# A change to a kernel

A Trainium2 kernel in Tile. Each change is traced through the code before it is run; then its result is given, and at the end why.

## The inputs

From the reference program:

~~~python
D_MODEL = 1024
BATCH = 1
SEQ = 1024
DEPTH = 2
HEAD_DIM = 64
D_MIX = D_MODEL
N_Q_HEADS = 8
N_KV_HEADS = 2
GQA_GROUP = N_Q_HEADS // N_KV_HEADS
ATTN_W = N_Q_HEADS * HEAD_DIM
KV_W = N_KV_HEADS * HEAD_DIM
N_SG_HEADS = 4
SG_W = N_SG_HEADS * HEAD_DIM
SG_CHUNK = 128
N_CONV_GROUPS = 4
CONV_W = N_CONV_GROUPS * HEAD_DIM
CONV_K = 3
D_FF = 2816
Q_BLOCK = 128
GRID_W = 64
ROPE_THETA = 10000.0
AXIS_DIM = HEAD_DIM // 2
EPS = 1e-6
PROJ_SPLITS = (ATTN_W, KV_W, KV_W, SG_W, SG_W, CONV_W, CONV_W, CONV_W)
PROJ_W = sum(PROJ_SPLITS)
kernel_name = "hybrid_parallel_heads_encoder"
_drawn_inputs = setup_inputs
def setup_inputs(seed: int = 0) -> dict:
    key = jax.random.key(seed)
    ks = jax.random.split(key, 16)
    f32 = jnp.float32
    nrm = lambda k, shape, s: jax.random.normal(k, shape, f32) * s
    res_scale = (2.0 * DEPTH) ** -0.5
    return {
        "x": jax.random.normal(ks[0], (BATCH, SEQ, D_MODEL), f32),
        "norm1_g": 1.0 + nrm(ks[1], (DEPTH, D_MODEL), 0.02),
        "w_in": nrm(ks[2], (DEPTH, D_MODEL, PROJ_W), D_MODEL ** -0.5),
        "q_norm_g": 1.0 + nrm(ks[3], (DEPTH, HEAD_DIM), 0.02),
        "k_norm_g": 1.0 + nrm(ks[4], (DEPTH, HEAD_DIM), 0.02),
        "sg_norm_g": 1.0 + nrm(ks[5], (DEPTH, SG_W), 0.02),
        "sg_w": nrm(ks[6], (DEPTH, N_SG_HEADS, SG_CHUNK, SG_CHUNK), 0.5 * SG_CHUNK ** -0.5),
        "sg_b": 1.0 + nrm(ks[7], (DEPTH, N_SG_HEADS, SG_CHUNK), 0.1),
        "conv_w": nrm(ks[8], (DEPTH, CONV_K, CONV_W), CONV_K ** -0.5),
        "w_out": nrm(ks[9], (DEPTH, D_MIX, D_MODEL), D_MIX ** -0.5 * res_scale),
        "norm2_g": 1.0 + nrm(ks[10], (DEPTH, D_MODEL), 0.02),
        "ffn_w_up": nrm(ks[11], (DEPTH, D_MODEL, 2 * D_FF), D_MODEL ** -0.5),
        "ffn_conv_w": nrm(ks[12], (DEPTH, CONV_K, 2 * D_FF), CONV_K ** -0.5),
        "ffn_w_down": nrm(ks[13], (DEPTH, D_FF, D_MODEL), D_FF ** -0.5 * res_scale),
    }
def setup_inputs(seed=0):
    import zlib
    import numpy as np
    out = dict(_drawn_inputs(seed))
    spreads = {}
    factors = {'norm1_g': 3.778,
     'q_norm_g': 32.478,
     'k_norm_g': 34.12,
     'sg_norm_g': 40.319,
     'norm2_g': 18.286,
     'sg_b': 4.008}
    for name, (base, spread) in spreads.items():
        noise = np.random.default_rng([zlib.crc32(name.encode()), seed]).standard_normal(out[name].shape)
        drawn = base * np.exp(spread * noise) if base else spread * noise
        out[name] = __import__('jax').numpy.asarray(drawn.astype(out[name].dtype))
    for name, factor in factors.items():
        out[name] = (out[name] * factor).astype(out[name].dtype)
    return out
~~~

## The kernel

This version passes the check below.

~~~python
from contextlib import ExitStack
import concourse.bass as bass
import concourse.tile as tile
from concourse import mybir
from concourse._compat import with_exitstack
from concourse.masks import make_identity
F32 = mybir.dt.float32
F32R = mybir.dt.float32r
AF = mybir.ActivationFunctionType
ALU = mybir.AluOpType
AX = mybir.AxisListType
P = 128
D = 1024
NT = 1024
NB = NT // P
KC = D // P
DFF = 2816
NFF = DFF // P
EPS = 1e-6
C_K, C_SU, C_CB, C_CC, C_CX = 512, 768, 1280, 1536, 1792
FILL = (4.0, 1.5, 3.0)
TAIL = 1
LAG = 2
SLOTS = (0, 1, 3, 4)
QSLOT = 5
CHUNKS = (2, 3, 3, 3)
DW = (("E3", "E4", "E8", "W3"), ("H4", "E3", "E4"), ("H2", "E8", "W3"), ("H4", "E3", "E4"))
DA = ("E0", "E1", "E2", "E5")
DRING = (
    "W1", "W4", "Z0", "Z1", "G0", "G2", "G3", "W2", "E6", "E7", "E9", "G6", "G7", "W0",
    "W5", "G4", "G1", "G5",
)
D_LO = "vpvp"
D_T = "p"
D_SUM = "vvvv"
D_FIN = "vvvvvvvv"
UPRING = ("E5", "E0", "E1", "E2", "E6", "E7", "E9", "G6", "G7")
GK = "W0"
assert 2 * sum(CHUNKS) == NFF
WO_RAW = ("E5", "G1", "G0", "W1")
WO_H = "aaaa"
WO_L = "vpvp"
PRE = 16.0
CW0 = ("E8", "E1", "W0")
KVLEAD = 1
SGB = 3
QT0 = KVLEAD + 7
CWE = ("p", "p")
class Trunk:
    def __init__(self, ctx, tc, ins, out):
        self.tc, self.nc, self.out = tc, tc.nc, out
        self.i = ins
        nc = self.nc
        self.sb = ctx.enter_context(tc.tile_pool(name="sb", bufs=1))
        self.sm = ctx.enter_context(tc.tile_pool(name="sm", bufs=1))
        self.ps = ctx.enter_context(
            tc.tile_pool(name="ps", bufs=2, space=bass.MemoryType.PSUM)
        )
        self.n = 0
        self.ident = self.sm.tile([P, P], F32, tag="ident", name="ident")
        make_identity(nc, self.ident)
        self.identr = self.sm.tile([P, P], F32R, tag="identr", name="identr")
        nc.vector.tensor_copy(self.identr, self.ident)
        self.mhalf = self.sm.tile([P, 8], F32, tag="mhalf", name="mhalf")
        nc.gpsimd.memset(self.mhalf, -0.5)
        self.accn = 0
        self.splitn = 0
    def name(self, s):
        self.n += 1
        return f"{s}_{self.n}"
    def slot(self, tag, shape, dt=F32):
        return self.sb.tile([P] + list(shape), dt, tag=tag, name=self.name(tag))
    def S(self, tag, shape=(1024,), dt=F32):
        return self.slot(tag, shape, dt)
    def small(self, tag, shape, dt=F32, bufs=2):
        return self.sm.tile(list(shape), dt, tag=tag, bufs=bufs, name=self.name(tag))
    def big(self, dt=F32):
        return self.ps.tile([P, 1024], dt, tag="big", bufs=2, name=self.name("big"))
    def acc(self, kind=None, dt=F32):
        if kind is None:
            kind = ("pa", "po", "pa", "pf")[self.accn % 4]
            self.accn += 1
        return self.ps.tile(
            [P, 512], dt, tag=kind, bufs=2 if kind == "pa" else 1, name=self.name(kind)
        )
    def copy(self, eng, out, in_):
        nc = self.nc
        if eng == "a":
            nc.scalar.activation(out, in_, AF.Copy)
        elif eng == "v":
            nc.vector.tensor_copy(out, in_)
        else:
            nc.gpsimd.tensor_scalar(
                out=out, in0=in_, scalar1=1.0, scalar2=1.0, op0=ALU.mult, op1=ALU.mult
            )
    def split(self, h, l, src, eh, el):
        self.copy(eh, h, src)
        e = self.nc.vector if el == "v" else self.nc.gpsimd
        e.tensor_tensor(out=l, in0=src, in1=h.bitcast(F32), op=ALU.subtract)
    def rstd(self, ss, n, width=1, tag=""):
        ms = self.small("ms" + tag, [P, width], bufs=2)
        self.nc.gpsimd.tensor_scalar(
            out=ms, in0=ss, scalar1=1.0 / n, scalar2=EPS, op0=ALU.mult, op1=ALU.add
        )
        r = self.small("rs" + tag, [P, width], bufs=3)
        self.nc.gpsimd.tensor_tensor(out=r, in0=ms, in1=self.mhalf[:, 0:width], op=ALU.pow)
        return r
    def mm3(self, out, lh, ll, rh, rl, start, stop):
        mm = self.nc.tensor.matmul
        mm(out, lh, rh, start=start, stop=False)
        mm(out, lh, rl, start=False, stop=False)
        mm(out, ll, rh, start=False, stop=stop)
    def wpiece(self, src, raw, h, l, eh="p", el="p"):
        sh = list(src.shape[1:])
        w = self.S(raw, sh)
        self.nc.sync.dma_start(w, src)
        th, tl = self.S(h, sh, F32R), self.S(l, sh, F32R)
        self.split(th, tl, w, eh, el)
        return th, tl
    def consts(self, L):
        nc, i = self.nc, self.i
        raw = self.S("W4", [2, P])
        nc.gpsimd.memset(raw, 0.0)
        fw = i["ffn_conv_w"][L]
        for k in range(2):
            nc.sync.dma_start(
                raw[44 * k : 44 * k + 44, 0, :], fw[k].rearrange("(m c) -> m c", c=P)
            )
        nc.sync.dma_start(raw[0:44, 1, :], fw[2].rearrange("(m c) -> m c", c=P))
        nc.sync.dma_start(
            raw[88:94, 0, :], i["conv_w"][L].rearrange("k (j c) -> (k j) c", c=P)
        )
        nc.sync.dma_start(raw[94:98, 0, :], i["sg_b"][L])
        pt = self.acc()
        for j in range(2):
            nc.tensor.transpose(pt[:, j * P : (j + 1) * P], raw[:, j, :], self.ident)
        cst = self.small("cst", [P, 172], bufs=1)
        nc.vector.tensor_copy(cst, pt[:, 0:172])
        self.cst = cst
        half = self.small("csth", [P, 3, 22], bufs=1)
        for k, o in enumerate((22, 66, 150)):
            nc.vector.tensor_scalar_mul(half[:, k, :], cst[:, o : o + 22], 0.5)
        self.csth = half
        gs = self.small("gs", [P, 384], bufs=1)
        nc.sync.dma_start(gs[:, 0:64], i["q_norm_g"][L].partition_broadcast(P))
        nc.sync.dma_start(gs[:, 64:128], i["k_norm_g"][L].partition_broadcast(P))
        nc.sync.dma_start(gs[:, 128:384], i["sg_norm_g"][L].partition_broadcast(P))
        self.gs = gs
    def fcw(self, m, k):
        if m >= NFF:
            return self.csth[:, k, m - NFF : m - NFF + 1]
        o = (0, 44, 128)[k] + m
        return self.cst[:, o : o + 1]
    def ropetabs(self):
        nc = self.nc
        cs = self.S("W4", [2, 8, 64])
        nc.sync.dma_start(cs[:, 0], self.i["cos_tab"].rearrange("(b p) c -> p b c", p=P))
        nc.sync.dma_start(cs[:, 1], self.i["sin_tab"].rearrange("(b p) c -> p b c", p=P))
        res = []
        for n, tag in ((0, "Z0"), (1, "Z1")):
            g = self.gs[:, n * 64 : n * 64 + 64]
            if n == 0:
                g2 = self.small("gq", [P, 64], bufs=1)
                nc.vector.tensor_scalar_mul(g2, g, 0.125)
                g = g2
            t = self.slot(tag, [2, 8, 64])
            nc.vector.tensor_tensor(
                out=t[:, 0], in0=cs[:, 0], in1=g.unsqueeze(1).to_broadcast([P, 8, 64]),
                op=ALU.mult,
            )
            gv = g.rearrange("p (x s f) -> p x s f", x=2, s=2)
            tv = t[:, 1].rearrange("p b (x s f) -> p b x s f", x=2, s=2)
            sv = cs[:, 1].rearrange("p b (x s f) -> p b x s f", x=2, s=2)
            for x in range(2):
                for s in range(2):
                    nc.vector.tensor_tensor(
                        out=tv[:, :, x, s, :],
                        in0=sv[:, :, x, s, :],
                        in1=gv[:, x, 1 - s, :].unsqueeze(1).to_broadcast([P, 8, 16]),
                        op=ALU.mult,
                    )
            res.append(t)
        self.qtab, self.ktab = res
    def load_g(self, g, tag):
        t = self.slot(tag, [D])
        self.nc.sync.dma_start(t, g.partition_broadcast(P))
        return t
    def alloc_hT(self):
        tags = [p[hl] for hl in range(2) for p in self.hreg]
        return [self.slot(t, [KC, 512], F32R) for t in tags]
    def norm_a(self, b, xt, g, tags):
        nc = self.nc
        xs = self.S(tags[b % 2])
        ss = self.small("ss", [P, 1], bufs=4)
        nc.scalar.activation(xs, xt, AF.Square, accum_out=ss)
        r = self.rstd(ss, D, tag="x")
        nc.vector.scalar_tensor_tensor(
            out=xs, in0=xt, scalar=r, in1=g, op0=ALU.mult, op1=ALU.mult
        )
        return xs
    def norm_b(self, b, xs, hT):
        nc = self.nc
        pt = self.big()
        for k in range(KC):
            nc.tensor.transpose(
                pt[:, k * P : (k + 1) * P], xs[:, k * P : (k + 1) * P], self.ident
            )
        h, l = hT[b // 4], hT[2 + b // 4]
        s = slice((b % 4) * P, (b % 4 + 1) * P)
        pv = pt.rearrange("p (k t) -> p k t", k=KC)
        self.nc.scalar.activation(h[:, :, s], pv, AF.Copy)
        nc.vector.tensor_tensor(
            out=l[:, :, s], in0=pv, in1=h[:, :, s].bitcast(F32), op=ALU.subtract
        )
    def hblk(self, hT, b, k):
        s = slice((b % 4) * P, (b % 4 + 1) * P)
        return hT[b // 4][:, k, s], hT[2 + b // 4][:, k, s]
    def tok_mm(self, acc, hT, b, W, kper):
        for k in range(KC):
            lh, ll = self.hblk(hT, b, k)
            wh, wl = W[k // kper]
            self.mm3(acc, lh, ll, wh[:, k % kper, :], wl[:, k % kper, :], k == 0, k == KC - 1)
    def chan_mm_steps(self, acc, hT, half, W):
        wh, wl = W
        mm = self.nc.tensor.matmul
        for k in range(KC):
            h, l = hT[half][:, k, :], hT[2 + half][:, k, :]
            for j, (a, b) in enumerate(((wh, h), (wh, l), (wl, h))):
                mm(acc, a[:, k, :], b, start=k + j == 0, stop=k == KC - 1 and j == 2)
                if k < KC - 1 or j < 2:
                    yield
    def chan_mm(self, acc, hT, half, W):
        wh, wl = W
        for k in range(KC):
            self.mm3(
                acc, wh[:, k, :], wl[:, k, :], hT[half][:, k, :], hT[2 + half][:, k, :],
                k == 0, k == KC - 1,
            )
    def w_cols(self, L, c0, n):
        return self.i["w_in"][L][:, c0 : c0 + n].rearrange("(k p) c -> p k c", p=P)
    def load_wsv(self, L, js=range(4)):
        v = self.w_cols(L, C_SU, 512)
        raws = ("E8", "E9", "G6", "W0") if L == 0 else ("E8", "E9", "E8", "E9")
        for j in js:
            self.wsv[j] = self.wpiece(
                v[:, 2 * j : 2 * j + 2, :], raws[j], f"E{j}", f"E{4 + j}",
                *(("a", "v") if L == 0 and j % 2 == 0 else ("p", "p")),
            )
    def susv(self, L, b, hT):
        nc = self.nc
        if b % 4 == 0:
            self.su[b // 4] = self.S(f"G{b // 4}", [4, 256])
            self.vnh[b // 4] = self.S(f"G{2 + b // 4}", [4, 256], F32R)
            self.vnl[b // 4] = self.S(f"G{4 + b // 4}", [4, 256], F32R)
        acc = self.acc()
        self.tok_mm(acc, hT, b, self.wsv, 2)
        nc.scalar.activation(self.su[b // 4][:, b % 4, :], acc[:, 0:256], AF.Copy)
        vn = self.S("W5", [256])
        ss = self.small("ssv", [P, 1], bufs=2)
        nc.scalar.activation(vn, acc[:, 256:512], AF.Square, accum_out=ss)
        r = self.rstd(ss, 256, tag="v")
        nc.vector.scalar_tensor_tensor(
            out=vn, in0=acc[:, 256:512], scalar=r, in1=self.gs[:, 128:384],
            op0=ALU.mult, op1=ALU.mult,
        )
        self.split(self.vnh[b // 4][:, b % 4, :], self.vnl[b // 4][:, b % 4, :], vn, "p", "p")
    def load_sgw(self, L):
        nc = self.nc
        ws = self.S("W4", [4, P])
        nc.sync.dma_start(ws, self.i["sg_w"][L].rearrange("h p q -> p h q"))
        pt = self.acc()
        for h in range(4):
            nc.tensor.transpose(pt[:, h * P : (h + 1) * P], ws[:, h, :], self.ident)
        t = self.S("W2", [2, 4, P], F32R)
        pv = pt.rearrange("p (h q) -> p h q", h=4)
        nc.scalar.activation(t[:, 0], pv, AF.Copy)
        nc.vector.tensor_tensor(out=t[:, 1], in0=pv, in1=t[:, 0].bitcast(F32), op=ALU.subtract)
        self.wst = t
    def sg_half(self, half):
        nc = self.nc
        for h in range(4):
            acc = self.acc()
            av = acc[:, 0:256].rearrange("p (n c) -> p n c", c=64)
            cs = slice(h * 64, h * 64 + 64)
            self.mm3(
                av, self.wst[:, 0, h, :], self.wst[:, 1, h, :],
                self.vnh[half][:, :, cs], self.vnl[half][:, :, cs], True, True,
            )
            u = self.su[half][:, :, cs]
            nc.vector.scalar_tensor_tensor(
                out=u, in0=av, scalar=self.cst[:, 94 + h : 95 + h], in1=u,
                op0=ALU.add, op1=ALU.mult,
            )
        B = self.S(("E2", "W2")[half], [2, 512])
        for kc in range(2):
            acc = self.acc()
            for n in range(4):
                nc.tensor.transpose(
                    acc[:, n * P : (n + 1) * P],
                    self.su[half][:, n, kc * P : (kc + 1) * P], self.ident,
                )
            nc.scalar.activation(B[:, kc, :], acc, AF.Copy)
        self.mB[half] = B
    def conv3(self, t, u, w):
        nc = self.nc
        nc.scalar.activation(t, u, AF.Copy, scale=w[1])
        nc.vector.scalar_tensor_tensor(
            out=t[:, 1:NT], in0=u[:, 0 : NT - 1], scalar=w[0], in1=t[:, 1:NT],
            op0=ALU.mult, op1=ALU.add,
        )
        nc.vector.scalar_tensor_tensor(
            out=t[:, 0 : NT - 1], in0=u[:, 1:NT], scalar=w[2], in1=t[:, 0 : NT - 1],
            op0=ALU.mult, op1=ALU.add,
        )
    def cw_load(self, L, c0, n):
        return self.wpiece(
            self.w_cols(L, c0, P), "E5" if n else CW0[0], ("G6", "G7")[n % 2] if n else CW0[1],
            ("W0", "W3")[n % 2] if n else CW0[2], *(CWE if n == 0 else ("p", "p")),
        )
    def conv_steps(self, L, hT):
        nc = self.nc
        order = [(j, c) for j in range(2) for c in (C_CC, C_CX, C_CB)]
        self.mC = [None, None]
        W = {0: self.cw_load(L, order[0][1], 0)}
        for n, (j, c) in enumerate(order):
            if n + 1 < len(order):
                j2, c2 = order[n + 1]
                W[n + 1] = self.cw_load(L, c2 + j2 * P, n + 1)
            if c == C_CC:
                cc = self.S("G1")
            elif c == C_CX:
                t = self.mC[j] = self.S(("Z0", "Z1")[j])
            for half in range(2):
                s = slice(half * 512, half * 512 + 512)
                pm = self.acc("pf")
                yield from self.chan_mm_steps(pm, hT, half, W[n])
                if c == C_CC:
                    nc.scalar.activation(cc[:, s], pm, AF.Copy)
                elif c == C_CX:
                    nc.vector.tensor_tensor(out=cc[:, s], in0=pm, in1=cc[:, s], op=ALU.mult)
                    if half == 1:
                        w = [self.cst[:, 88 + 2 * k + j : 89 + 2 * k + j] for k in range(3)]
                        self.conv3(t, cc, w)
                else:
                    nc.vector.tensor_tensor(out=t[:, s], in0=pm, in1=t[:, s], op=ALU.mult)
                yield
    def load_kvw(self, L):
        v = self.w_cols(L, C_K, 256)
        self.kvw = [
            self.wpiece(v[:, 4 * j : 4 * j + 4, :], ("E8", "E9")[j], ("G6", "G7")[j],
                        ("W0", "W3")[j], "a", "v")
            for j in range(2)
        ]
    def load_qw(self, L):
        v = self.w_cols(L, 0, 512)
        h, l = (self.slot(t, [KC, 512], F32R) for t in self.xreg)
        for j in range(4):
            raw = self.S(("E8", "E9")[j % 2], [2, 512])
            self.nc.sync.dma_start(raw, v[:, 2 * j : 2 * j + 2, :])
            s = slice(2 * j, 2 * j + 2)
            self.split(h[:, s], l[:, s], raw, "pa"[j % 2], "pv"[j % 2])
        self.qw = [(h, l)]
    def rope(self, dst, acc, nh, tab, b, tmp):
        nc = self.nc
        w = nh * 64
        a3 = acc[:, 0:w].rearrange("p (h c) -> p h c", c=64)
        t1 = tmp[:, 0, 0:w].rearrange("p (h c) -> p h c", c=64)
        t2 = tmp[:, 1, 0:w].rearrange("p (h c) -> p h c", c=64)
        nc.scalar.activation(t2, a3, AF.Square)
        ss = self.small("ssq", [P, 8], bufs=2)
        nc.vector.tensor_reduce(out=ss[:, 0:nh], in_=t2, op=ALU.add, axis=AX.X)
        r = self.rstd(ss[:, 0:nh], 64, nh)
        C = tab[:, 0, b, :].unsqueeze(1).to_broadcast([P, nh, 64])
        nc.vector.tensor_tensor(out=t1, in0=a3, in1=C, op=ALU.mult)
        a5 = acc[:, 0:w].rearrange("p (g s f) -> p g s f", s=2, f=16)
        t5 = tmp[:, 1, 0:w].rearrange("p (g s f) -> p g s f", s=2, f=16)
        S = tab[:, 1, b, :].rearrange("p (x s f) -> p x s f", s=2, f=16)
        for s in range(2):
            for x in range(2):
                nc.vector.tensor_tensor(
                    out=t5[:, x::2, s, :], in0=a5[:, x::2, 1 - s, :],
                    in1=S[:, x, s, :].unsqueeze(1).to_broadcast([P, nh, 16]), op=ALU.mult,
                )
        nc.vector.tensor_tensor(out=t1, in0=t1, in1=t2, op=ALU.add)
        nc.gpsimd.tensor_tensor(
            out=dst.rearrange("p (h c) -> p h c", c=64), in0=t1,
            in1=r.unsqueeze(2).to_broadcast([P, nh, 64]), op=ALU.mult,
        )
    def kv_block(self, b, hT):
        nc = self.nc
        if b % 4 == 0:
            for g in range(2):
                self.kT[g][b // 4] = self.S(("E9", "W1", "W4", "W5")[2 * g + b // 4], [2, 512], F32R)
            self.V[b // 4] = self.S(("E3", "E4")[b // 4], [4, 2, 2, 64], F32R)
        acc = self.acc("pa")
        self.tok_mm(acc[:, 0:256], hT, b, self.kvw, 4)
        av = acc[:, 128:256].rearrange("p (g c) -> p g c", c=64)
        V = self.V[b // 4]
        nc.scalar.activation(V[:, b % 4, :, 0, :], av, AF.Copy)
        nc.vector.tensor_tensor(
            out=V[:, b % 4, :, 1, :], in0=av, in1=V[:, b % 4, :, 0, :].bitcast(F32),
            op=ALU.subtract,
        )
        kr = self.small("kr", [P, 128], bufs=2)
        if b == 0:
            self.ktmp = self.S("E5", [4, 2, 128])
        tmp = self.ktmp[:, b % 4]
        self.rope(kr, acc, 2, self.ktab, b, tmp)
        if b == 0:
            self.kcat = self.S("E0", [2, 2, 2, 2, 64], F32R)
        kc = self.kcat[:, b % 2]
        k3 = kr.rearrange("p (g c) -> p g c", c=64)
        kb = k3.unsqueeze(2).to_broadcast([P, 2, 2, 64])
        self.split(kc[:, :, 0], kc[:, :, 1], kb, "a", "v")
        pt = self.acc(("po", "pf")[b % 2], dt=F32R)
        kf = kc.rearrange("p g l d c -> p (g l) (d c)")
        for j in range(4):
            nc.tensor.transpose(pt[:, j * P : (j + 1) * P], kf[:, j, :], self.identr)
        for g in range(2):
            nc.scalar.activation(
                self.kT[g][b // 4][:, :, (b % 4) * P : (b % 4 + 1) * P],
                pt[:, g * 256 : g * 256 + 256].rearrange("p (l t) -> p l t", l=2), AF.Copy,
            )
    def q_block(self, b, hT):
        if b % 2 == 0:
            self.q[b // 2] = self.S(f"G{2 + b // 2}", [2, 512])
        acc = self.big()[:, 0:512]
        self.tok_mm(acc, hT, b, self.qw, 8)
        tmp = self.S(f"E{6 + b % 2}", [2, 512])
        self.rope(self.q[b // 2][:, b % 2, :], acc, 8, self.qtab, b, tmp)
    def q_transpose(self, b):
        nc = self.nc
        q = self.q[b // 2][:, b % 2, :]
        pt = self.big()[:, 0:512]
        for j in range(4):
            nc.tensor.transpose(
                pt[:, j * P : (j + 1) * P], q[:, j * P : (j + 1) * P], self.ident
            )
        pv = pt.rearrange("p (j t) -> p j t", j=4)
        qT = self.S("G0", [4, 2, P], F32R)
        for e in range(2):
            src = pv[64 * e : 64 * e + 64]
            h = qT[0:64, :, e, :]
            nc.scalar.activation(h, src, AF.Copy)
            nc.vector.tensor_tensor(
                out=qT[64:128, :, e, :], in0=src, in1=h.bitcast(F32), op=ALU.subtract
            )
        self.qT = qT.rearrange("p j e t -> p (j e) t")
    def ring(self):
        self.phn += 1
        return f"E{6 + self.phn % 3}"
    def att_scores(self, u, r, pu):
        nc = self.nc
        g = u % 2
        S = self.big()
        for half in range(2):
            o = S[:, half * 512 : half * 512 + 512]
            q = self.qT[:, 4 * g + r, :]
            nc.tensor.matmul(o, q, self.kT[g][half][:, 0, :], start=True, stop=False)
            nc.tensor.matmul(o, q, self.kT[g][half][:, 1, :], start=False, stop=True)
        nm = self.small("nm", [P, 1], bufs=4)
        nc.vector.tensor_reduce(out=nm, in_=S, op=ALU.max, axis=AX.X, negate=True)
        sm = self.small("sm", [P, 1], bufs=4)
        p = pu[:, r, :]
        nc.scalar.activation(p, S, AF.Exp, bias=nm, accum_out=sm)
        rv = self.small("rv", [P, 1], bufs=4)
        nc.vector.reciprocal(rv, sm)
        nc.gpsimd.tensor_scalar(
            out=p, in0=p, scalar1=rv, scalar2=1.0, op0=ALU.mult, op1=ALU.mult
        )
    def att_T(self, kc, pu):
        nc = self.nc
        pt = self.acc("pa")
        for r in range(4):
            nc.tensor.transpose(
                pt[:, r * P : (r + 1) * P], pu[:, r, kc * P : (kc + 1) * P], self.ident
            )
        hl = self.S(self.ring(), [2, 512], F32R)
        nc.scalar.activation(hl[:, 0, :], pt, AF.Copy)
        nc.vector.tensor_tensor(
            out=hl[:, 1, :], in0=pt, in1=hl[:, 0, :].bitcast(F32), op=ALU.subtract
        )
        return hl
    def att_PV(self, u, kc, O, hl):
        v = self.V[kc // 4][:, kc % 4, u % 2].rearrange("p l c -> p (l c)")
        self.nc.tensor.matmul(O, v, hl[:, 0, :], start=kc == 0, stop=False)
        self.nc.tensor.matmul(O, v, hl[:, 1, :], start=False, stop=kc == 7)
    def att_out(self, u, O):
        nc = self.nc
        b, g = u // 2, u % 2
        th = b // 4
        if b % 4 == 0:
            self.mA[th][g] = self.S((("E0", "E1"), ("G2", "G3"))[th][g], [2, 512])
        Ov = O.rearrange("p (j e t) -> p j e t", j=2, e=2)
        tmp = self.small("ot", [P, 2, P], bufs=2)
        s = slice((b % 4) * P, (b % 4 + 1) * P)
        A = self.mA[th][g]
        nc.scalar.activation(tmp[0:64], Ov[64:128, :, 0, :], AF.Copy)
        nc.scalar.activation(tmp[64:128], Ov[0:64, :, 1, :], AF.Copy)
        nc.vector.tensor_tensor(out=A[0:64, :, s], in0=Ov[0:64, :, 0, :], in1=tmp[0:64], op=ALU.add)
        nc.vector.tensor_tensor(
            out=A[64:128, :, s], in0=Ov[64:128, :, 1, :], in1=tmp[64:128], op=ALU.add
        )
    def attention(self, filler):
        NU = 2 * NB
        due = PRE
        prev = None
        left = []
        for u in range(NU + 2):
            if u < NU:
                pu = self.slot(self.xreg[u % 2], [4, 1024])
            O, hls = None, []
            for kc in range(8):
                if u == 0:
                    while due >= 1:
                        next(filler, None)
                        due -= 1
                if 0 < u <= NU:
                    hls.append(self.att_T(kc, prev))
                if u < NU and kc in SLOTS:
                    self.att_scores(u, SLOTS.index(kc), pu)
                if u % 2 == 1 and u < NU - 1 and kc == QSLOT:
                    self.q_transpose(u // 2 + 1)
                if u <= NU:
                    due += FILL[0] if u == 0 else FILL[2] if u == NU else FILL[1]
                while due >= 1:
                    next(filler, None)
                    due -= 1
                if left:
                    self.att_PV(*left.pop(0))
                    if not left:
                        self.att_out(u - 2, O0)
                if 0 < u <= NU and kc >= LAG:
                    O = O or self.acc("po")
                    self.att_PV(u - 1, kc - LAG, O, hls[kc - LAG])
            if 0 < u <= NU:
                for kc in range(8 - LAG, 8 - TAIL):
                    self.att_PV(u - 1, kc, O, hls[kc])
                left = [(u - 1, kc, O, hls[kc]) for kc in range(8 - TAIL, 8)]
                O0 = O
                if not left:
                    self.att_out(u - 1, O)
            prev = pu
    def load_wo0(self, L):
        v = self.i["w_out"][L][:, 0:512].rearrange("(k p) c -> p k c", p=P)
        T = [self.slot(t, [2, 4, 512], F32R) for t in self.xreg]
        raws = []
        for j in range(4):
            raw = self.S(WO_RAW[j], [2, 512])
            k = (4, 6, 0, 2)[j]
            self.nc.sync.dma_start(raw, v[:, k : k + 2, :])
            raws.append(raw)
        for j in range(4):
            t, s = T[j // 2], slice(2 * (j % 2), 2 * (j % 2) + 2)
            self.split(t[:, 0, s, :], t[:, 1, s, :], raws[j], WO_H[j], WO_L[j])
        self.wo0 = [(t[:, 0], t[:, 1]) for t in (T[1], T[0])]
    def load_wo1(self, L):
        v = self.i["w_out"][L][:, 512:1024].rearrange("(k p) c -> p k c", p=P)
        raws = []
        for j in range(4):
            raw = self.S(("E5", "E8", "E3", "E4")[j], [2, 512])
            self.nc.sync.dma_start(raw, v[:, 2 * j : 2 * j + 2, :])
            raws.append(raw)
        self.wo1 = []
        for j in range(4):
            th = self.S(("E9", "W1", "W4", "W5")[j], [2, 512], F32R)
            tl = self.S(("G4", "G0", "E6", "E7")[j], [2, 512], F32R)
            self.split(th, tl, raws[j], "pa"[j % 2], "pv"[j % 2])
            self.wo1.append((th, tl))
    def out_proj(self, b, half):
        nc = self.nc
        th = b // 4
        s = slice((b % 4) * P, (b % 4 + 1) * P)
        t = slice(b * P, (b + 1) * P)
        n = b % 2
        mh = self.S(("G6", "G7")[n], [8, P], F32R)
        ml = self.S(("W0", "W3")[n], [8, P], F32R)
        srcs = [
            (slice(4, 6), self.mB[th][:, :, s]), (6, self.mC[0][:, t]), (7, self.mC[1][:, t]),
            (slice(0, 2), self.mA[th][0][:, :, s]), (slice(2, 4), self.mA[th][1][:, :, s]),
        ]
        for k, src in srcs:
            self.split(mh[:, k, :], ml[:, k, :], src, "a", "p")
        acc = self.acc()
        W, kper = (self.wo0, 4) if half == 0 else (self.wo1, 2)
        for n, k in enumerate([4, 5, 6, 7, 0, 1, 2, 3]):
            wh, wl = W[k // kper]
            self.mm3(
                acc, mh[:, k, :], ml[:, k, :], wh[:, k % kper, :], wl[:, k % kper, :], n == 0, n == 7
            )
        xv = self.x[b][:, half * 512 : half * 512 + 512]
        nc.vector.tensor_tensor(out=xv, in0=acc, in1=xv, op=ALU.add)
    def norm2_alloc(self):
        self.raw = [self.slot(t, [KC, 512]) for t in self.hreg[0]]
        self.A = {n: self.slot(t, [2, 4, 512], F32R) for n, t in zip(("11", "12"), self.xreg)}
    def norm2_b(self, b, xs):
        nc = self.nc
        pt = self.big()
        for k in range(KC):
            nc.tensor.transpose(
                pt[:, k * P : (k + 1) * P], xs[:, k * P : (k + 1) * P], self.ident
            )
        pv = pt.rearrange("p (k t) -> p k t", k=KC)
        s = slice((b % 4) * P, (b % 4 + 1) * P)
        nc.scalar.activation(self.raw[b // 4][:, :, s], pv, AF.Copy)
        if b == 4:
            self.A["22"] = self.slot(self.xo[0], [2, 4, 512], F32R)
        for n, k in (("11", 0), ("12", 4)) if b < 4 else (("22", 4),):
            h, l = self.A[n][:, 0, :, s], self.A[n][:, 1, :, s]
            self.split(h, l, pv[:, k : k + 4, :], "a", "v")
    def norm2_s(self, b):
        nc = self.nc
        s = slice((b % 4) * P, (b % 4 + 1) * P)
        a11, a12 = self.raw[0][:, 0:4, s], self.raw[0][:, 4:8, s]
        a21, a22 = self.raw[1][:, 0:4, s], self.raw[1][:, 4:8, s]
        tt = nc.vector.tensor_tensor
        tt(out=a22, in0=a21, in1=a22, op=ALU.add)
        tt(out=a21, in0=a11, in1=a21, op=ALU.subtract)
        tt(out=a11, in0=a22, in1=a11, op=ALU.subtract)
        tt(out=a12, in0=a12, in1=a11, op=ALU.subtract)
    def norm2_end(self):
        r0, r1 = self.raw
        for n, src, where, els in (
            ("S3", r1[:, 0:4], ("G0", "G2", "G3", "W2"), "vp"),
            ("S1", r1[:, 4:8], self.xo[1], "vp"),
            ("S2", r0[:, 0:4], ("W1", "W4", "Z0", "Z1"), "vv"),
            ("S4", r0[:, 4:8], ("W5", "G4", "G1", "G5"), "vp"),
        ):
            if isinstance(where, str):
                t = self.A[n] = self.slot(where, [2, 4, 512], F32R)
                for k in (0, 2):
                    self.split(t[:, 0, k : k + 2], t[:, 1, k : k + 2], src[:, k : k + 2], "a", els[k // 2])
            else:
                t = self.A[n] = [self.S(w, [2, 512], F32R) for w in where]
                for k in range(2):
                    self.split(t[k], t[2 + k], src[:, 2 * k : 2 * k + 2], "a", els[k])
    def a_op(self, n, k):
        t = self.A[n]
        if isinstance(t, list):
            return t[k // 2][:, k % 2, :], t[2 + k // 2][:, k % 2, :]
        return t[:, 0, k, :], t[:, 1, k, :]
    def up_prep(self, L, f):
        nc = self.nc
        raws = []
        for j, m in enumerate((f, NFF + f)):
            v = self.i["ffn_w_up"][L][:, m * P : (m + 1) * P].rearrange("(k p) c -> p k c", p=P)
            w = self.S(("E3", "E4", "E8", "W3")[(2 * f + j) % 4], [KC, P])
            nc.sync.dma_start(w, v)
            raws += [w[:, 0:4], w[:, 4:8]]
        b11, b21, b12, b22 = raws
        B = {}
        def split(n, src, el="p"):
            t = self.S(UPRING[self.wun % len(UPRING)], [2, 4, P], F32R)
            self.wun += 1
            self.split(t[:, 0], t[:, 1], src, "a", el)
            B[n] = t
        def sub(out, a, b):
            nc.gpsimd.tensor_tensor(out=out, in0=a, in1=b, op=ALU.subtract)
        split("11", b11, "v")
        sub(b11, b12, b11)
        split("T1", b11)
        sub(b11, b22, b11)
        split("T2", b11, "v")
        split("21", b21)
        sub(b12, b22, b12)
        split("T3", b12, "v")
        split("22", b22)
        sub(b21, b21, b11)
        split("T4", b21)
        return B
    def block_mm(self, out, a, B, first, last):
        mm = self.nc.tensor.matmul
        for k in range(4):
            h, l = self.a_op(a, k)
            wh, wl = B[:, 0, k, :], B[:, 1, k, :]
            for j, (w, x) in enumerate(((wh, h), (wh, l), (wl, h))):
                mm(
                    out, w, x, start=first and k + j == 0, stop=k == 3 and j == 2,
                    skip_group_check=True,
                )
    def up_tile(self, f, B):
        nc = self.nc
        tmp = self.slot(self.hreg[0][1 - f % 2], [4, 1024])
        ug, uv, tg, tv = (tmp[:, n, :] for n in range(4))
        lo, hi = slice(0, 512), slice(512, 1024)
        p1, u1, p5 = tg[:, lo], tv[:, lo], tv[:, hi]
        add = lambda out, ps, sb: nc.vector.tensor_tensor(out=out, in0=ps, in1=sb, op=ALU.add)
        cp = lambda out, ps: nc.scalar.activation(out, ps, AF.Copy)
        u, c2, c5 = (self.acc(t) for t in ("pa", "po", "pf"))
        self.block_mm(u, "11", B["11"], True, False)
        cp(p1, u)
        self.block_mm(c5, "S1", B["T1"], True, False)
        cp(p5, c5)
        self.block_mm(u, "S2", B["T2"], False, False)
        cp(u1, u)
        self.block_mm(c2, "12", B["21"], True, True)
        add(ug[:, lo], c2, p1)
        self.block_mm(u, "S3", B["T3"], False, False)
        add(uv[:, hi], u, p5)
        self.block_mm(c5, "S4", B["22"], False, True)
        add(uv[:, lo], c5, u1)
        self.block_mm(u, "22", B["T4"], False, True)
        cp(ug[:, hi], u)
        cv, cg = self.big(), self.big()
        self.conv3(cv, uv, [self.fcw(NFF + f, k) for k in range(3)])
        self.conv3(cg, ug, [self.fcw(f, k) for k in range(3)])
        nc.scalar.activation(ug, cg, AF.Tanh, scale=0.5)
        nc.vector.scalar_tensor_tensor(
            out=tg, in0=ug, scalar=1.0, in1=cg, op0=ALU.add, op1=ALU.mult
        )
        if f % 2 == 0:
            self.gk = self.S(GK)
            nc.vector.tensor_tensor(out=self.gk, in0=cv, in1=tg, op=ALU.mult)
            nc.sync.dma_start(self.gdram[f // 2][:, 0, :], self.gk[:, lo])
            return
        nc.vector.tensor_tensor(out=tv, in0=cv, in1=tg, op=ALU.mult)
        a11, a21, a12, a22 = self.gk[:, lo], self.gk[:, hi], tv[:, lo], tv[:, hi]
        s3, s2, s1, s4 = (tmp[:, n // 2, (n % 2) * 512 : (n % 2) * 512 + 512] for n in range(4))
        for e, o, p, q, op in (
            (0, s3, a11, a21, ALU.subtract), (1, s1, a21, a22, ALU.add),
            (2, s2, s1, a11, ALU.subtract), (3, s4, a12, s2, ALU.subtract),
        ):
            self.vp(D_SUM[e]).tensor_tensor(out=o, in0=p, in1=q, op=op)
        nc.sync.dma_start(self.gdram[f // 2][:, 5:7, :], tv.rearrange("p (a c) -> p a c", a=2))
        nc.sync.dma_start(
            self.gdram[f // 2][:, 1:5, :], tmp[:, 0:2, :].rearrange("p n (a c) -> p (n a) c", a=2)
        )
    def vp(self, e):
        return self.nc.vector if e == "v" else self.nc.gpsimd
    def down_w(self, L, c, i0):
        W = []
        for tag in DW[c]:
            if tag[0] == "H":
                t = self.slot(tag, [4, D])
                W += [t[:, n, :] for n in range(4)]
            else:
                W.append(self.S(tag))
        for n, w in enumerate(W):
            f = 2 * i0 + n
            self.nc.sync.dma_start(w, self.i["ffn_w_down"][L][f * P : (f + 1) * P, :])
        lo, hi = slice(0, 512), slice(512, 1024)
        return [(W[2 * n][:, lo], W[2 * n][:, hi], W[2 * n + 1][:, lo], W[2 * n + 1][:, hi])
                for n in range(len(W) // 2)]
    def down_split(self, src):
        t = self.S(DRING[self.drn % len(DRING)], [2, 512], F32R)
        self.drn += 1
        self.split(t[:, 0], t[:, 1], src, "a", D_LO[self.drn % len(D_LO)])
        return t
    def down_ops(self, c, i0, W, m, G):
        sub = lambda o, p, q: self.vp(D_T).tensor_tensor(out=o, in0=p, in1=q, op=ALU.subtract)
        ops = []
        for n, (b11, b12, b21, b22) in enumerate(W):
            if m % 2 == 0:
                w = min(2, 7 - m)
                G[n] = self.S(DA[self.dan % len(DA)], [2, 512])
                self.dan += 1
                self.nc.sync.dma_start(G[n][:, 0:w], self.gdram[i0 + n][:, m : m + w, :])
            if m == 1:
                sub(b11, b12, b11)
                sub(b12, b22, b12)
            elif m == 2:
                sub(b12, b22, b11)
            elif m == 6:
                sub(b21, b21, b12)
            a = self.down_split(G[n][:, m % 2])
            ops.append((a, self.down_split((b11, b12, b12, b11, b22, b21, b21)[m])))
        return ops
    def down_chunk(self, L, c, i0, W, store):
        nc = self.nc
        first, last = c == 0, c + 1 == len(CHUNKS)
        x0, x1 = self.xt
        lo, hi = slice(0, 512), slice(512, 1024)
        dst = [self.Y[0], self.Y[1], self.Y[2], self.Y[3], x0[:, :, hi], x0[:, :, lo], x1[:, :, lo]]
        G = {}
        for m in range(7):
            ops = self.down_ops(c, i0, W, m, G)
            for h in range(2):
                kind = self.dpn % 4
                self.dpn += 1
                if kind % 2 == 0:
                    t = self.big()
                    banks = [t[:, lo], t[:, hi]]
                else:
                    banks = [self.acc(k) for k in (("pa", "pa"), ("po", "pf"))[kind // 2]]
                for j, o in enumerate(banks):
                    s = slice((2 * h + j) * P, (2 * h + j + 1) * P)
                    for n, (a, b) in enumerate(ops):
                        self.mm3(o, a[:, 0, s], a[:, 1, s], b[:, 0], b[:, 1], n == 0, n == len(ops) - 1)
                if kind % 2 == 0:
                    parts = [(t.rearrange("p (j c) -> p j c", j=2), dst[m][:, 2 * h : 2 * h + 2])]
                else:
                    parts = [(banks[j], dst[m][:, 2 * h + j]) for j in range(2)]
                for src, d in parts:
                    if first and m < 4:
                        nc.scalar.activation(d, src, AF.Copy)
                    else:
                        nc.vector.tensor_tensor(out=d, in0=src, in1=d, op=ALU.add)
                if last:
                    s = slice(2 * h, 2 * h + 2)
                    y1, y4, y3, y5 = (y[:, s] for y in self.Y)
                    x11, x12, x21, x22 = x0[:, s, lo], x0[:, s, hi], x1[:, s, lo], x1[:, s, hi]
                    todo = {
                        0: [(x11, y1, 0)],
                        2: [(y3, y1, 1), (x12, y3, 2), (y4, y3, 3), (x21, y4, 4), (x22, y4, 5)],
                        3: [(x12, y5, 6), (x22, y5, 7)],
                    }
                    for d, y, e in todo.get(m, ()):
                        self.vp(D_FIN[e]).tensor_tensor(out=d, in0=d, in1=y, op=ALU.add)
                    if store is not None and m >= 5:
                        for b in (2 * h, 2 * h + 1):
                            b += 4 * (m - 5)
                            nc.sync.dma_start(store[b], self.x[b])
    def alloc_x(self, tags):
        t = [self.slot(tag, [4, D]) for tag in tags]
        self.xt = t
        self.x = [t[b // 4][:, b % 4, :] for b in range(NB)]
    def load_x(self, b, src):
        self.nc.sync.dma_start(self.x[b], src[b])
    def run(self, depth):
        nc, i = self.nc, self.i
        xin = i["x"][0].rearrange("(b p) d -> b p d", p=P)
        xout = self.out[0].rearrange("(b p) d -> b p d", p=P)
        gdram = self.tc.dram_tile([NFF // 2, P, 7, 512], F32, name="gdram")
        self.gdram = [gdram[n] for n in range(NFF // 2)]
        self.xreg, self.hreg = ("H0", "H1"), [("H2", "H3"), ("H4", "H5")]
        for L in range(depth):
            if L == 0:
                self.alloc_x(self.xreg)
            hT = self.alloc_hT()
            self.su, self.vnh, self.vnl = [0, 0], [0, 0], [0, 0]
            self.mB, self.mA = [0, 0], [[0, 0], [0, 0]]
            self.kT, self.V, self.q = [[0, 0], [0, 0]], [0, 0], [0] * 4
            self.phn = self.wun = 0
            self.wsv = [None] * 4
            if L > 0:
                g1 = self.load_g(i["norm1_g"][L], "W1")
                self.load_wsv(L)
                self.consts(L)
            xs = [None] * NB
            for b in range(NB + 2):
                if b < NB:
                    if L == 0:
                        self.load_x(b, xin)
                        if b == 0:
                            g1 = self.load_g(i["norm1_g"][L], "W1")
                            self.load_wsv(L, (0, 1))
                        elif b == 1:
                            self.load_wsv(L, (2, 3))
                            self.consts(L)
                    xs[b] = self.norm_a(b, self.x[b], g1, ("Z0", "Z1"))
                if 0 <= b - 1 < NB:
                    self.norm_b(b - 1, xs[b - 1], hT)
                if 0 <= b - 2 < NB:
                    self.susv(L, b - 2, hT)
            self.load_kvw(L)
            self.load_sgw(L)
            self.load_qw(L)
            self.ropetabs()
            if L > 0:
                for b in range(NB):
                    nc.sync.dma_start(xout[b], self.x[b])
            self.sg_half(0)
            for n in range(NB + KVLEAD):
                if n < NB:
                    self.kv_block(n, hT)
                if n == SGB:
                    self.sg_half(1)
                if n >= KVLEAD:
                    self.q_block(n - KVLEAD, hT)
                if n == QT0:
                    self.q_transpose(0)
            filler = self.conv_steps(L, hT)
            with self.tc.manual_schedule(engines={mybir.EngineType.PE}):
                self.attention(filler)
                for _ in filler:
                    pass
            self.load_wo0(L)
            self.xo = self.hreg[1]
            self.alloc_x(self.xo)
            for b in range(NB):
                self.load_x(b, xin if L == 0 else xout)
            self.load_wo1(L)
            for b in range(NB):
                self.out_proj(b, 0)
            g2 = self.load_g(i["norm2_g"][L], "E8")
            self.norm2_alloc()
            B = {}
            for b in range(NB + 2):
                if b < NB:
                    self.out_proj(b, 1)
                    nc.sync.dma_start(xout[b], self.x[b])
                if 0 <= b - 1 < NB:
                    xs[b - 1] = self.norm_a(b - 1, self.x[b - 1], g2, ("G1", "G5"))
                if 0 <= b - 2 < NB:
                    self.norm2_b(b - 2, xs[b - 2])
                    if b - 2 >= 4:
                        self.norm2_s(b - 2)
            self.norm2_end()
            B[0] = self.up_prep(L, 0)
            for f in range(NFF):
                if f + 1 < NFF:
                    B[f + 1] = self.up_prep(L, f + 1)
                self.up_tile(f, B.pop(f))
            self.alloc_x(self.xreg)
            for b in range(NB):
                self.load_x(b, xout)
            self.drn = self.dan = self.dpn = 0
            i0, nxt = 0, self.down_w(L, 0, 0)
            ya, yb = (self.slot(t, [2, 4, 512]) for t in ("H3", "H5"))
            self.Y = [ya[:, 0], ya[:, 1], yb[:, 0], yb[:, 1]]
            for c, size in enumerate(CHUNKS):
                W, i1 = nxt, i0 + size
                if c + 1 < len(CHUNKS):
                    nxt = self.down_w(L, c + 1, i1)
                self.down_chunk(L, c, i0, W, xout if L == depth - 1 else None)
                i0 = i1
@with_exitstack
def trunk(ctx: ExitStack, tc: tile.TileContext, ins, out, depth):
    Trunk(ctx, tc, ins, out).run(depth)
_INS = [
    "x", "norm1_g", "w_in", "q_norm_g", "k_norm_g", "sg_norm_g", "sg_w", "sg_b", "conv_w",
    "w_out", "norm2_g", "ffn_w_up", "ffn_conv_w", "ffn_w_down",
]
_OUTS = [((1, 1024, 1024), "float32")]
def _rope_tables():
    import numpy as np
    f = np.float32
    inv = (f(1.0) / np.power(f(10000.0), np.arange(16, dtype=f) * f(2) / f(32))).astype(f)
    t = np.arange(NT)
    cos, sin = [], []
    for pos in (t // 64, t % 64):
        a = (pos.astype(f)[:, None] * inv[None, :]).astype(np.float64)
        c, s = np.cos(a).astype(f), np.sin(a).astype(f)
        cos += [c, c]
        sin += [-s, s]
    return np.concatenate(cos, 1), np.concatenate(sin, 1)
def kernel(**inputs):
    import numpy as _np
    import concourse.bacc as _bacc
    import concourse.tile as _tile
    from concourse import mybir as _mybir
    from concourse.bass_utils import run_bass_kernel_spmd as _run
    nc = _bacc.Bacc("TRN2", target_bir_lowering=False, num_devices=1)
    arrays, aps = {}, {}
    data = {n: _np.ascontiguousarray(inputs[n]) for n in _INS}
    data["cos_tab"], data["sin_tab"] = _rope_tables()
    for name, a in data.items():
        arrays[f"in_{name}_dram"] = a
        aps[name] = nc.dram_tensor(
            f"in_{name}_dram", a.shape, _mybir.dt.from_np(a.dtype), kind="ExternalInput"
        ).ap()
    out = nc.dram_tensor(
        "out_0_dram", _OUTS[0][0], _mybir.dt.from_np(_np.dtype(_OUTS[0][1])), kind="ExternalOutput"
    ).ap()
    with _tile.TileContext(nc, schedule_with_timeline_sim=True) as tc:
        trunk(tc, aps, out, inputs["w_in"].shape[0])
    r = _run(nc, [arrays], core_ids=[0])
    return r.results[0]["out_0_dram"]
~~~

## The check

Each version is built for the chip and then run in the instruction-level simulator with its race detector on. The run must end, and the outputs must be finite and agree with the reference within bounds. A version can fail by a data race, a semaphore race, a deadlock, NaN or inf, wrong values, a read of memory that it has not written, or a refusal by the build. The simulator fills memory that was never written with NaN and refuses most reads of bytes that still belong to an earlier tile. Tile gives a tile its slot at its first write; tiles of one tag take their slots in the order in which the code first writes them, while other ready work may be reordered; a deadlock over slots is found when the kernel is built. The race detector takes semaphore waits and drains, with what follows from them, as order. Queue order serves between TensorE's matmuls and transposes, except in the row-tile case below; on another engine it does not order a compute instruction's write after an earlier compute instruction's read, whatever the distance. It also counts as data races, when nothing orders them, two engines on one PSUM bank and 32-partition quadrant, reads included; two matmuls from different row tiles of one tiling mode into one bank and quadrant; and two Pool instructions in which different Q7 cores both read or both write the same 16 partitions, the cores being counted from each operand's start partition. A wait on an engine's compute instruction covers its earlier compute instructions. Most reads of SBUF or PSUM bytes last written under another tensor's name are refused, padding included.

## Change 1, to the kernel above

~~~diff
--- before.py
+++ after.py
@@ -34,7 +34,7 @@
 D_T = "p"
 D_SUM = "vvvv"
 D_FIN = "vvvvvvvv"
-UPRING = ("E5", "E0", "E1", "E2", "E6", "E7", "E9", "G6", "G7")
+UPRING = ("E0", "E1", "E2", "E5", "E6", "E7", "E9", "G6", "G7")
 GK = "W0"
 assert 2 * sum(CHUNKS) == NFF
 WO_RAW = ("E5", "G1", "G0", "W1")
@@ -621,9 +621,9 @@
     def norm2_end(self):
         r0, r1 = self.raw
         for n, src, where, els in (
-            ("S3", r1[:, 0:4], ("G0", "G2", "G3", "W2"), "vp"),
             ("S1", r1[:, 4:8], self.xo[1], "vp"),
             ("S2", r0[:, 0:4], ("W1", "W4", "Z0", "Z1"), "vv"),
+            ("S3", r1[:, 0:4], ("G0", "G2", "G3", "W2"), "vp"),
             ("S4", r0[:, 4:8], ("W5", "G4", "G1", "G5"), "vp"),
         ):
             if isinstance(where, str):
@@ -639,35 +639,36 @@
         if isinstance(t, list):
             return t[k // 2][:, k % 2, :], t[2 + k // 2][:, k % 2, :]
         return t[:, 0, k, :], t[:, 1, k, :]
-    def up_prep(self, L, f):
-        nc = self.nc
+    def up_load(self, L, f):
         raws = []
         for j, m in enumerate((f, NFF + f)):
             v = self.i["ffn_w_up"][L][:, m * P : (m + 1) * P].rearrange("(k p) c -> p k c", p=P)
             w = self.S(("E3", "E4", "E8", "W3")[(2 * f + j) % 4], [KC, P])
-            nc.sync.dma_start(w, v)
+            self.nc.sync.dma_start(w, v)
             raws += [w[:, 0:4], w[:, 4:8]]
+        return raws
+    def up_split(self, src, el="p"):
+        t = self.S(UPRING[self.wun % len(UPRING)], [2, 4, P], F32R)
+        self.wun += 1
+        self.split(t[:, 0], t[:, 1], src, "a", el)
+        return t
+    def up_prep(self, f, raws, B):
         b11, b21, b12, b22 = raws
-        B = {}
-        def split(n, src, el="p"):
-            t = self.S(UPRING[self.wun % len(UPRING)], [2, 4, P], F32R)
-            self.wun += 1
-            self.split(t[:, 0], t[:, 1], src, "a", el)
-            B[n] = t
         def sub(out, a, b):
-            nc.gpsimd.tensor_tensor(out=out, in0=a, in1=b, op=ALU.subtract)
-        split("11", b11, "v")
+            self.nc.gpsimd.tensor_tensor(out=out, in0=a, in1=b, op=ALU.subtract)
+        if not B:
+            B["11"] = self.up_split(b11, "v")
         sub(b11, b12, b11)
-        split("T1", b11)
+        B["T1"] = self.up_split(b11)
         sub(b11, b22, b11)
-        split("T2", b11, "v")
-        split("21", b21)
+        B["T2"] = self.up_split(b11, "v")
+        if "21" not in B:
+            B["21"] = self.up_split(b21)
         sub(b12, b22, b12)
-        split("T3", b12, "v")
-        split("22", b22)
+        B["T3"] = self.up_split(b12, "v")
+        B["22"] = self.up_split(b22)
         sub(b21, b21, b11)
-        split("T4", b21)
-        return B
+        B["T4"] = self.up_split(b21)
     def block_mm(self, out, a, B, first, last):
         mm = self.nc.tensor.matmul
         for k in range(4):
@@ -678,22 +679,39 @@
                     out, w, x, start=first and k + j == 0, stop=k == 3 and j == 2,
                     skip_group_check=True,
                 )
-    def up_tile(self, f, B):
-        nc = self.nc
-        tmp = self.slot(self.hreg[0][1 - f % 2], [4, 1024])
+    def up_ahead(self, f, raws):
+        B = {"11": self.up_split(raws[0], "v"), "21": self.up_split(raws[1], "v")}
+        u, c2 = self.acc("pa"), self.acc(("po", "pf")[f])
+        self.block_mm(u, "11", B["11"], True, False)
+        self.block_mm(c2, "12", B["21"], True, True)
+        if f == 0:
+            self.p1 = self.S(GK)
+        p1 = self.p1[:, f * 512 : f * 512 + 512]
+        self.nc.scalar.activation(p1, u, AF.Copy)
+        return B, u, c2, p1
+    def up_tile(self, f, B, ahead=None):
+        nc = self.nc
+        if f < 2:
+            self.tmp[f] = self.slot(self.hreg[0][1 - f], [4, 1024])
+        tmp = self.tmp[f % 2]
         ug, uv, tg, tv = (tmp[:, n, :] for n in range(4))
         lo, hi = slice(0, 512), slice(512, 1024)
-        p1, u1, p5 = tg[:, lo], tv[:, lo], tv[:, hi]
+        p1, p5, u1 = tg[:, lo], tg[:, hi], tv[:, lo]
         add = lambda out, ps, sb: nc.vector.tensor_tensor(out=out, in0=ps, in1=sb, op=ALU.add)
         cp = lambda out, ps: nc.scalar.activation(out, ps, AF.Copy)
-        u, c2, c5 = (self.acc(t) for t in ("pa", "po", "pf"))
-        self.block_mm(u, "11", B["11"], True, False)
-        cp(p1, u)
+        if ahead:
+            u, c2, p1 = ahead
+            c5 = self.big()[:, lo] if f == 0 else self.acc("po")
+        else:
+            u, c2, c5 = (self.acc(t) for t in ("pa", "po", "pf"))
+            self.block_mm(u, "11", B["11"], True, False)
+            cp(p1, u)
         self.block_mm(c5, "S1", B["T1"], True, False)
         cp(p5, c5)
         self.block_mm(u, "S2", B["T2"], False, False)
         cp(u1, u)
-        self.block_mm(c2, "12", B["21"], True, True)
+        if not ahead:
+            self.block_mm(c2, "12", B["21"], True, True)
         add(ug[:, lo], c2, p1)
         self.block_mm(u, "S3", B["T3"], False, False)
         add(uv[:, hi], u, p5)
@@ -709,7 +727,7 @@
             out=tg, in0=ug, scalar=1.0, in1=cg, op0=ALU.add, op1=ALU.mult
         )
         if f % 2 == 0:
-            self.gk = self.S(GK)
+            self.gk = tv if f == 0 else self.S(GK)
             nc.vector.tensor_tensor(out=self.gk, in0=cv, in1=tg, op=ALU.mult)
             nc.sync.dma_start(self.gdram[f // 2][:, 0, :], self.gk[:, lo])
             return
@@ -882,9 +900,9 @@
             self.load_wo1(L)
             for b in range(NB):
                 self.out_proj(b, 0)
-            g2 = self.load_g(i["norm2_g"][L], "E8")
+            g2 = self.load_g(i["norm2_g"][L], "E5")
             self.norm2_alloc()
-            B = {}
+            ahead, raws, self.tmp = [], {}, [None, None]
             for b in range(NB + 2):
                 if b < NB:
                     self.out_proj(b, 1)
@@ -895,12 +913,19 @@
                     self.norm2_b(b - 2, xs[b - 2])
                     if b - 2 >= 4:
                         self.norm2_s(b - 2)
+                if b - 2 in (4, 6):
+                    f = len(ahead)
+                    raws[f] = self.up_load(L, f)
+                    ahead.append(self.up_ahead(f, raws[f]))
             self.norm2_end()
-            B[0] = self.up_prep(L, 0)
+            B = {0: ahead[0][0], 1: ahead[1][0]}
+            self.up_prep(0, raws[0], B[0])
             for f in range(NFF):
                 if f + 1 < NFF:
-                    B[f + 1] = self.up_prep(L, f + 1)
-                self.up_tile(f, B.pop(f))
+                    if f + 1 >= 2:
+                        raws[f + 1], B[f + 1] = self.up_load(L, f + 1), {}
+                    self.up_prep(f + 1, raws.pop(f + 1), B[f + 1])
+                self.up_tile(f, B.pop(f), ahead[f][1:] if f < 2 else None)
             self.alloc_x(self.xreg)
             for b in range(NB):
                 self.load_x(b, xout)
~~~

### Trace

1. The diff, in order.
 - `UPRING` now starts E0, E1, E2, E5.
 - `norm2_end` makes S3 third, after S1 and S2. Tags are unchanged.
 - `up_prep` is cut into `up_load` (E3/E4/E8/W3), `up_split` (ring tags) and `up_prep`, which skips "11" and "21" when already present.
 - New `up_ahead` writes PSUM tags pa and po (f=0) or pa and pf (f=1), and `p1` in W0.
 - `up_tile` keeps two tmp tiles (H3, H2), takes `ahead`, places c5 in big (f=0) or po (f=1), and moves p5 to `tg[:, hi]`.
 - For f=0, `gk` is `tv` of tmp[0].
 - g2 moves from E8 to E5.
 - The norm2 loop calls `up_load` and `up_ahead` at b=6 and b=8. The loop over f is adapted.

2. SBUF tags at b=6. `up_load(L, 0)` takes (2·0+j)%4, so E3 and E4. Their last tiles are the raws of `load_wo1`, read by its splits long before. `up_split` takes E0 and E1, which hold mA[0][0] and mA[0][1]. These are read by `out_proj(b, 1)` only for b<4, already emitted. W0 is `ml` for even b. `out_proj(6, 1)` comes earlier in the same trip, and b=7 uses W3. These slots close.

3. SBUF tags at b=8. `up_load(L, 1)` takes E8 and W3. W3 was last `ml` of `out_proj(7, 1)`, and E8 no longer holds g2. The ring gives E2 (mB[0], last read at b=3) and E5 (g2). Does g2 still have a reader? `norm_a(7)` stands earlier in the b=8 trip and is the last one. This closes.

4. Are the operands of the early matmuls written? `up_ahead(0)` reads A["11"] and A["12"], columns 0 to 511, filled by `norm2_b(0..3)` at b=2..5. The weights b11 and b21 are raws[0] and raws[1]. In `up_prep` that list is named `b11, b21, b12, b22`, so "11" and "21" get the right blocks. `sub(b11, b12, b11)` comes after the "11" split and does not touch b21. Values close.

5. The changed scratch. In `up_tile(0)` p5 is in tg hi, u1 in tv lo, and p1 in W0. All are read by adds before tg is overwritten by `(tanh+1)*cg` and tv by gk. `up_tile(1)` reads `self.gk` from tmp[0], and tmp[0] is next written in `up_tile(2)`. This is a write after read on a tile Tile tracks. `self.S(GK)` at f=2 follows the last read of p1 in `up_tile(1)`. It closes.

6. PSUM slots. pa has two buffers; po and pf have one each. After b=6, u(0) holds one pa and c2(0) holds the only po. The next `acc()` is in `out_proj(7, 1)`, at b=7. Which kind does it get? `kind = ("pa", "po", "pa", "pf")[self.accn % 4]`, counted only for calls without a kind.
 In layer 0: `consts` makes 1; `susv` makes 1 for each of 8 blocks, total 9; `load_sgw` makes 1, total 10; `sg_half` makes 4+2=6 and runs twice, total 22. `kv_block`, `att_T`, attention's O and `conv_steps` all pass a kind. `norm_b`, `q_block` and `q_transpose` use `big()`. `out_proj(b, 0)` adds 8, total 30.
 So `out_proj(b, 1)` uses index 30+b. For b=0, 30%4=2 gives pa. For b=6, 36%4=0 gives pa. For b=7, 37%4=1 gives po.

7. When does c2(0) release po? It is written by `self.block_mm(c2, "12", B["21"], True, True)` in `up_ahead(0)`, ahead of `out_proj(7, 1)` in code order, so by the rule on tiles of one tag it has po first. Its only reader is `add(ug[:, lo], c2, p1)` in `up_tile(0)`. There `ug` lies in `self.tmp[0] = self.slot(self.hreg[0][1], ...)`, tag H3.

8. When is H3 free for that tile? H3 holds `self.raw[1]`, from `self.raw = [self.slot(t, [KC, 512]) for t in self.hreg[0]]`. `norm2_b(b)` writes it for b=4..7, and its last readers are the S1 and S3 splits of `norm2_end`, which cover all 512 columns, block 7 included. Block 7 of raw[1] comes from `norm2_b(7)`, which reads xs[7] from `norm_a(7)`, which reads x[7]. The last column half of x[7] is written by `nc.vector.tensor_tensor(out=xv, in0=acc, in1=xv, op=ALU.add)` in `out_proj(7, 1)`.

9. The chain closes on itself: `out_proj(7, 1)` needs po; po needs the add in `up_tile(0)`; the add needs H3; H3 needs `norm2_end`; `norm2_end` needs `norm2_b(7)` and so `out_proj(7, 1)`. Can reordering break it? Letting `out_proj(7, 1)` take po before c2(0) would reverse the first writes of the tag. Moving the add earlier is impossible, as its output has no slot. Neither way out exists.

10. The other early tiles, briefly. At b=8 u(1) takes the second pa and c2(1) takes pf. After b=7 no kindless `acc()` comes before the up phase, and `norm2_b(7)` uses big. In `up_tile(0)` c5 is a big tile, and cv and cg then take two more big tiles in turn. c5 is last read by `add(uv[:, lo], c5, u1)`, before the convolution can need its slot. In `up_tile(1)` c5 takes po after c2(0). These would run if b=7 could.

11. The same bank is not shared by two live tiles, and the open groups of u sit in banks of their own. The Trainium skill's PSUM page says `first_mm` clears bits over the 2 KiB bank holding the output, so other groups do not disturb them. No wrong sum arises there.

12. Weighing. Operands, SBUF tags and accumulation groups close. The slot cycle on po in layer 0 depends on no timing, only on the count 37%4=1 and on code order, and it is met while slots are handed out. The forecast is a deadlock over slots, found at the build.

Verdict before the run: it deadlocks (chance of passing: 3 in 100).

### Result

The version deadlocked.

~~~text
DeadlockException: Deadlock detected!
Tile E3_1012_5131 (needed by I-5132, InstDMACopy from kernel.py::647) is waiting for a slot of tag 'E3' of pool 'sb' (bufs=1); all of that tag's slots are held by E3_958_4806.
Tile E8_1025_5245 (needed by I-5246, InstDMACopy from kernel.py::647) is waiting for a slot of tag 'E8' of pool 'sb' (bufs=1); all of that tag's slots are held by E8_978_4931.
Tile E4_1013_5133 (needed by I-5134, InstDMACopy from kernel.py::647) is waiting for a slot of tag 'E4' of pool 'sb' (bufs=1); all of that tag's slots are held by E4_959_4808.
Tile E5_981_4938 (needed by I-4939, InstActivation from kernel.py::89) is waiting for a slot of tag 'E5' of pool 'sb' (bufs=1); all of that tag's slots are held by E5_902_4406.
Tile H0_1306_7976 (needed by I-7978, InstDMACopy from kernel.py::836) is waiting for a slot of tag 'H0' of pool 'sb' (bufs=1); all of that tag's slots are held by H0_905_4410.
Tile E6_998_5014 (needed by I-5015, InstActivation from kernel.py::89) is waiting for a slot of tag 'E6' of pool 'sb' (bufs=1); all of that tag's slots are held by E6_875_4095.
Tile E9_1000_5022 (needed by I-5023, InstActivation from kernel.py::89) is waiting for a slot of tag 'E9' of pool 'sb' (bufs=1); all of that tag's slots are held by E9_870_4086.
Tile H1_1307_7977 (needed by I-7982, InstDMACopy from kernel.py::836) is waiting for a slot of tag 'H1' of pool 'sb' (bufs=1); all of that tag's slots are held by H1_906_4411.
Tile W3_979_4933 (needed by I-4934, InstDMACopy from kernel.py::647) is waiting for a slot of tag 'W3' of pool 'sb' (bufs=1); all of that tag's slots are held by W3_966_4845.
Tile H4_1314_7996 (needed by I-7999, InstDMACopy from kernel.py::758) is waiting for a slot of tag 'H4' of pool 'sb' (bufs=1); all of that tag's slots are held by H4_957_4799.
Tile po_967_4856 (needed by I-4857, InstMatmult from kernel.py::110) is waiting for a slot of tag 'po' of pool 'ps' (bufs=1); all of that tag's slots are held by po_963_4817.
[cut]
~~~

## Trying a fix

Steps 6 to 9 found it. `po_967_4856` is the tile of `out_proj(7, 1)`, index 37, and its holder `po_963_4817` is c2 of `up_ahead(0)`. The message is cut after that line. The repair fixes the count in both layers, so trip 7 draws pf.

~~~diff
--- before.py
+++ after.py
@@ -904,4 +904,5 @@
             self.norm2_alloc()
             ahead, raws, self.tmp = [], {}, [None, None]
+            self.accn = 0
             for b in range(NB + 2):
                 if b < NB:
~~~

With `accn` at 0 before the loop, `out_proj(b, 1)` draws index b: pa at 6, pf at 7. The early c2(0) keeps po, and pf is free again for c2(1) at b=8. Layer 1 then starts at 8, whose kinds repeat those of layer 0, so the cure holds there too. The risk is a second fault in the up phase that the deadlock hid; the ring, the scratch halves and the big tiles close on recount. Chance of passing: 88 in 100.

The patched version passed the check.

The pass confirms that the slot cycle on `po` is gone and that no second fault hid behind it in either layer; the patched version was not run on a chip. `self.accn = 0` cures the fault. It adds no instruction, and both early `up_ahead` calls stay in their trips. With the new draws c2(1) waits on `pf` for the add in `out_proj(7, 1)`, and that add needs nothing from c2(1). It gives up only the old rotation of kinds from there on. Passing a kind other than `po` to `self.acc()` in `out_proj(7, 1)` would be another place to mend; it was not tried.

## Why change 1 failed

The deciding rule is the one in the stated check: tiles of one tag are first written in code order. With one buffer on `po`, block 7 therefore could not go ahead of c2. Before the change no c2 held `po` that early: `up_tile` allocated c2 after `norm2_end`, when every `out_proj` had already drawn its accumulator.

On a chip. The build stops while the instructions are being ordered, so no program exists and nothing reaches a chip.

The trace in hindsight. The forecast of a deadlock was right. Steps 6 to 9 decided it and hold: the count of calls without a kind, 37 % 4 = 1 for block 7, and the chain from c2 through H3 and `norm2_end` back to `out_proj(7, 1)`. The printed lines show the wait on `po` and its holder; the link through H3 is read from the code, as no line for H3 is printed.

The patched version keeps `up_ahead(0)` at b=6 and changes only the kinds drawn from the reset on. Its pass therefore supports, in the simulator, what steps 2 to 5 and 10 closed by reading: the reused tags, the moved scratch and the early accumulators.

To carry over. When a change moves a PSUM accumulator ahead of the code that frees its reader's output slot, list every later allocation of that tag up to that reader, rotating kinds counted out, and check that none of them that must finish before the reader can run has to wait for the accumulator's slot; with more than one buffer, count the free ones.
